# A change to a kernel

A Trainium2 kernel in raw Bass. Each change is traced through the code before it is run; then its result is given, and at the end why.

## The inputs

From the reference program:

~~~python
D_MODEL = 2048
BATCH = 1
SEQ = 1024
DEPTH = 1
CHUNK = 64
EPS = 1e-6
NEG_INF = -1e30
A_HEADS = 6
A_DK = 128
A_DV = 128
A_QF = A_HEADS * A_DK
A_WIDTH = A_HEADS * A_DV
B_HEADS = 5
B_DH = 128
B_WIDTH = B_HEADS * B_DH
B_PREV_CHUNKS = 8
B_BAND = B_PREV_CHUNKS + 1
REL_CLIP = 128
C_HEADS = 5
C_DK = 64
C_DV = 128
C_QK = C_HEADS * C_DK
C_WIDTH = C_HEADS * C_DV
ROPE_BASE = 10000.0
D_MIX = A_WIDTH + B_WIDTH + C_WIDTH
SPLIT_SIZES = (A_QF, A_QF, A_WIDTH, A_WIDTH,
               B_WIDTH, B_WIDTH, B_WIDTH, B_WIDTH,
               C_QK, C_QK, C_WIDTH, C_WIDTH)
D_IN = 2 * A_QF + 2 * A_WIDTH + 4 * B_WIDTH + 2 * C_QK + 2 * C_WIDTH
kernel_name = "hybrid_hgrn2_bandattn_retention"
_drawn_inputs = setup_inputs
def setup_inputs(seed: int = 0) -> dict:
    key = jax.random.key(seed)
    ks = jax.random.split(key, 8)
    x = jax.random.normal(ks[0], (BATCH, SEQ, D_MODEL), jnp.float32)
    w_in = jax.random.normal(ks[1], (DEPTH, D_MODEL, D_IN), jnp.float32) * D_MODEL ** -0.5
    norm_gain = 1.0 + 0.05 * jax.random.normal(ks[2], (DEPTH, D_MODEL), jnp.float32)
    lb_logits = 0.5 * jax.random.normal(ks[3], (DEPTH, A_QF), jnp.float32)
    hgrn_norm_gain = 1.0 + 0.05 * jax.random.normal(ks[4], (DEPTH, A_DV), jnp.float32)
    rel_bias = 0.1 * jax.random.normal(ks[5], (DEPTH, B_HEADS, 2 * REL_CLIP + 1), jnp.float32)
    w_out = jax.random.normal(ks[6], (DEPTH, D_MIX, D_MODEL), jnp.float32) * D_MIX ** -0.5
    final_gain = 1.0 + 0.05 * jax.random.normal(ks[7], (D_MODEL,), jnp.float32)
    return {"x": x, "w_in": w_in, "norm_gain": norm_gain, "lb_logits": lb_logits,
            "hgrn_norm_gain": hgrn_norm_gain, "rel_bias": rel_bias, "w_out": w_out,
            "final_gain": final_gain}
def setup_inputs(seed=0):
    import zlib
    import numpy as np
    out = dict(_drawn_inputs(seed))
    spreads = {}
    factors = {'hgrn_norm_gain': 3.414, 'rel_bias': 29.628}
    for name, (base, spread) in spreads.items():
        noise = np.random.default_rng([zlib.crc32(name.encode()), seed]).standard_normal(out[name].shape)
        drawn = base * np.exp(spread * noise) if base else spread * noise
        out[name] = __import__('jax').numpy.asarray(drawn.astype(out[name].dtype))
    for name, factor in factors.items():
        out[name] = (out[name] * factor).astype(out[name].dtype)
    return out
~~~

## The kernel

This version passes the check below. Parts that the changes do not touch are left out, as marked.

~~~python
from contextlib import ExitStack
import numpy as np
import concourse.bass as bass
from concourse import mybir
F32 = mybir.dt.float32
F32R = mybir.dt.float32r
I8 = mybir.dt.int8
ALU = mybir.AluOpType
ACT = mybir.ActivationFunctionType
AX_X = mybir.AxisListType.X
P = 128
D_MODEL, SEQ = 2048, 1024
# ... lines 13 to 15 left out
BLK = SEQ // P
HALF = 512
# ... lines 18 to 20 left out
A_HEADS, A_DK = 6, 128
# ... lines 22 to 59 left out
YSLOTS = 4
LEVELS = [64, 32, 16, 8, 4, 2, 1]
NL = len(LEVELS)
NM = NL - 1
# ... lines 64 to 70 stand in the diff
M0_C, M1_C = M0_B + B_HEADS * B_M0, M1_B + B_HEADS * B_M1
PARTS_C = A_HEADS * A_PARTS
M0_O = M0_C + C_HEADS * C_M0
def shape_tables():
# ... lines 75 to 80 left out
    start = np.ones((P, HALF), np.float32)
    start[:, ::P] = 0
    half = C_DK // 2
    freq = np.float32(10000.0) ** (-np.linspace(0.0, 1.0, half, dtype=np.float32))
    ang = np.arange(SEQ, dtype=np.float32)[:, None] * freq[None, :].astype(np.float32)
# ... lines 86 to 97 left out
def build(nc, xT, wi, w, wo, gain, lbl, hgain, relb, fgain, ident_d, level_d, start_d, rot_d, dec_d, outT):
    y_dram = nc.dram_tensor("y_scratch", (UNITS, P, SEQ), F32, kind="Internal").ap()
    z_dram = nc.dram_tensor("z_scratch", (TO, P, SEQ), F32, kind="Internal").ap()
    rel_dram = nc.dram_tensor("rel_scratch", (B_HEADS, BAND + P), F32, kind="Internal").ap()
    with ExitStack() as ctx:
        def sb(name, shape, dt=F32):
            return ctx.enter_context(nc.sbuf_tensor(name, shape, dt))
        def sem(name):
            return ctx.enter_context(nc.semaphore(name))
# ... lines 107 to 110 left out
        row = 4 * SEQ
        at = next_at()
        mv_hi = sb("mv_hi", [P, KB, SEQ], F32R)
        mv_lo = sb("mv_lo", [P, KB, SEQ], F32R)
        raws = over("raws", [P, RAWS, HALF], at + HK * row)
        sum_sq = [over(f"sum_sq{n}", [P, HALF], at + (HK + RAWS // 2) * row + n * row // 2) for n in range(2)]
        y_in = over("y_in", [P, YSLOTS, SEQ], at + (KB + HK) * row)
        acc_in = over("acc_in", [P, 2 * KB, SEQ], at)
# ... lines 119 to 123 left out
        arena = sb("arena", [P, 16, SEQ])
        in_hi = [over(f"in_hi{t}", [P, HK, HALF], arena_at + 8 * t * row, F32R) for t in range(2)]
        in_lo = [over(f"in_lo{t}", [P, HK, HALF], arena_at + (8 * t + 4) * row, F32R) for t in range(2)]
        x_first = over("x_first", [P, HK, HALF], arena_at + 8 * row)
        sq_first = over("sq_first", [P, HK, HALF], arena_at + 12 * row)
        rstd_at = next_at()
        rstd = sb("rstd", [P, SEQ])
# ... lines 131 to 133 left out
        part_hi = sb("part_hi", [P, HALF], F32R)
        part_lo = sb("part_lo", [P, HALF], F32R)
        stage = sb("stage", [P, SEQ])
        x_even = over("x_even", [P, SEQ], part_at)
        x_entry = [x_even, stage]
        in_raws = [over(f"in_raw{m}", [P, HALF], (at + 15 * row, at + 31 * row, rstd_at)[m // 2] + m % 2 * row // 2)
# ... lines 140 to 153 left out
        arena_r = over("arena_r", [P, 16, SEQ], arena_at, F32R)
        def arr(n):
            return arena[:, n, :]
        ones_f32 = stage[:, 0:P]
        def blocks(n):
            return arena[:, n, :].rearrange("p (c t) -> p c t", c=BLK)
        T2, GATE, VT, V, Y, ST, KDT, QE = range(8)
        K, LV1, LV0, B, T3, T1, Q, SC = range(8, 16)
# ... lines 162 to 173 left out
        def half(n):
            return slice(n * HALF, n * HALF + HALF)
# ... lines 176 to 195 left out
        prj = [ctx.enter_context(nc.psum_tensor(f"prj{n}", [P, SEQ], F32)) for n in range(2)]
        mix = [ctx.enter_context(nc.psum_tensor(f"mix{n}", [P, SEQ], F32)) for n in range(2)]
        def bank(s):
            return prj[(s // 2) % 2][:, half(s % 2)]
        def mixb(n):
            return mix[n][:, :].rearrange("p (c t) -> p c t", c=BLK)
# ... lines 202 to 232 left out
        filled = [sem("mix0_filled"), sem("mix1_filled")]
# ... lines 234 to 242 left out
        rstd_ready = sem("rstd_ready")
# ... lines 244 to 247 left out
        silu_sig = sem("silu_sig")
        silu_done = sem("silu_done")
# ... lines 250 to 258 left out
        k_ready = sem("k_ready")
# ... lines 260 to 266 left out
        qe_exp = sem("qe_exp")
        qe_ready = sem("qe_ready")
        kd_diff = sem("kd_diff")
        kd_exp = sem("kd_exp")
        kd_ready = sem("kd_ready")
        end_ready = sem("end_ready")
        state_ready = sem("state_ready")
# ... lines 274 to 280 stand in the diff
        y_stored = sem("y_stored")
        bias_in = sem("bias_in")
        bias_ready = sem("bias_ready")
# ... lines 284 to 410 left out
        def _(sp):
# ... lines 412 to 450 left out
            def store_tile(g):
                sp.wait_ge(tile_evicted, g - IN_TILES + 1)
                sp.dma_start(z_dram[g], stage[:]).then_inc(z_stored, 16)
# ... lines 454 to 541 left out
            sp.wait_ge(filled[1], M1_C + C_M1 * C_HEADS)
# ... lines 543 to 584 left out
        def _(pool):
# ... lines 586 to 588 left out
            nc.gpsimd.tensor_tensor(ones[:], ones_f32, ones_f32, ALU.mult).then_inc(ones_ready, 1)
# ... lines 590 to 605 left out
            for n in range(IN_GRANULES, W0 + 2 * OPEN):
                q, done = wslot(n), n - IN_GRANULES
                pool.wait_ge(w_in[q], 16 * (done // NG + 1))
                nc.gpsimd.tensor_scalar(w_hi[q][:], w_sum[q][:], 1.0, None, ALU.mult).then_inc(w_hi_done, 1)
# ... lines 610 to 620 left out
        def _(pe):
# ... lines 622 to 636 left out
            def project(g, stages):
# ... lines 638 to 642 left out
                for k in range(KB):
# ... lines 644 to 648 left out
                    for wt, mv in ((w_hi, mv_hi), (w_hi, mv_lo), (w_lo, mv_hi)):
                        for side in range(2):
                            last = nc.tensor.matmul(
                                prj[pair][:, half(side)], wt[wslot(q)][:, kk, :], mv[:, k, half(side)],
# ... lines 653 to 658 left out
            def fill(n, before):
                if not (isinstance(before, int) and before == 0):
                    pe.wait_ge(drained[n], before)
            def transposes(n, src, wait, value, before):
                pe.wait_ge(const_in, 112)
                pe.wait_ge(wait, value)
                fill(n, before)
                for c in range(BLK):
                    last = nc.tensor.transpose(mixb(n)[:, c, :], blocks(src)[:, c, :], ident[:])
                last.then_inc(filled[n], 1)
            def a_vtr(u):
                return transposes(0, VT, z2_in, 16 * (u + 1), A_M0 * u + 4)
            def part_sums(out, use):
# ... lines 672 to 689 stand in the diff
                    m = n % 2
                    pe.wait_ge(lv_ready, 2 * (NM * u + n + 1))
                    fill(m, (A_M0 * u + n // 2) if m == 0 else (A_M1 * u + 1 + n // 2))
                    size = LEVELS[n]
                    for c in range(BLK):
                        if n < WIDE:
                            for early in range(0, P, 2 * size):
                                late = early + size
                                out_row = early + size * (c % 2)
                                last = nc.tensor.matmul(
                                    mixb(m)[out_row:out_row + size, c, late:late + size],
                                    blocks(LV[n % 2])[:, c, early:early + size],
                                    blocks(LV[n % 2])[:, c, late:late + size], start=True, stop=True)
                        else:
                            for at in range(0, P, ROWS):
                                part = blocks(LV[n % 2])[:, c, at:at + ROWS]
                                last = nc.tensor.matmul(mixb(m)[at:at + ROWS, c, at:at + ROWS], part, part,
                                                        start=True, stop=True)
                    last.then_inc(filled[m], 1)
                return stage
            def a_kdtr(u):
                def stage():
                    transposes(1, T3, kd_ready, u + 1, A_M1 * u + 4)
                    a_vtr(u)
                return stage
            def a_state(u):
                def stage():
                    pe.wait_ge(drained[1], A_M1 * u + 5)
                    pe.wait_ge(drained[0], A_M0 * u + 5)
                    for c in range(BLK - 1):
                        last = nc.tensor.matmul(mixb(1)[:, c, :], blocks(KDT)[:, c, :],
                                                blocks(V)[:, c, :], start=True, stop=True)
                    last.then_inc(filled[1], 1)
                return stage
            def a_out(u):
                def stage():
                    pe.wait_ge(drained[1], A_M1 * u + 6)
                    pe.wait_ge(qe_ready, u + 1)
                    fill(0, A_M0 * u + 5)
                    for c in range(BLK):
                        last = nc.tensor.matmul(mixb(0)[:, c, :], blocks(V)[:, c, :],
                                                blocks(SC)[:, c, :], start=True, stop=(c == 0))
                        if c > 0:
                            last = nc.tensor.matmul(mixb(0)[:, c, :], blocks(ST)[:, c, :],
                                                    blocks(QE)[:, c, :], start=False, stop=True)
                    last.then_inc(filled[0], 1)
                return stage
            def sum_squares(n, use, half, before):
                def stage():
                    cols = slice(half * HALF, half * HALF + HALF)
                    if half == 0:
                        fill(n, before)
                    last = part_sums(mix[n][:, cols], use + half)
# ... lines 743 to 749 stand in the diff
                nk = max(2, min(p + 1, B_BAND))
                first, out_at = max(p, nk - 1) + 1 - nk, score_at(p)
                cuts = [0, nk * P] if nk < B_BAND else [0, 3 * P, nk * P]
                for lo, hi in zip(cuts, cuts[1:]):
                    keys = slice(first * P + lo, first * P + hi)
                    for wt, mv in ((BQH, BKH), (BQH, BK), (BQ, BKH)):
                        last = nc.tensor.matmul(
                            mix[0][:, out_at + lo:out_at + hi], arena_r[:, wt, p * P:p * P + P],
                            arena_r[:, mv, keys], start=(wt == BQH and mv == BKH), stop=(wt == BQ))
                last.then_inc(filled[0], 1)
            def b_ptr(i, p):
                pe.wait_ge(p_ready, BLK * i + p + 1)
                fill(1, M1_B + B_M1 * i + 2 * p)
                nk = min(p + 1, B_BAND)
                for j in range(nk):
                    last = nc.tensor.transpose(mixb(1)[:, j, :], blocks(BP[p % 2])[:, j, :], ident[:])
                last.then_inc(filled[1], 1)
            def b_pv(i, p):
                fill(1, M1_B + B_M1 * i + 2 * p + 1)
                nk = min(p + 1, B_BAND)
                for j in range(nk):
                    last = nc.tensor.matmul(mixb(1)[:, 5, :], blocks(V)[:, p + 1 - nk + j, :],
                                            blocks(BT[p % 2])[:, j, :], start=(j == 0),
                                            stop=(j == nk - 1))
                last.then_inc(filled[1], 1)
            def b_visit(i, n):
                def stage():
                    if n >= 2:
                        b_pv(i, n - 2)
                    if n < BLK:
                        b_scores(i, n)
                    if 1 <= n <= BLK:
                        b_ptr(i, n - 1)
                return stage
# ... lines 784 to 789 left out
            def c_scores(i):
                def stage():
                    pe.wait_ge(c_k, i + 1)
                    pe.wait_ge(c_rot, i + 1)
                    fill(1, M1_C + C_M1 * i + 1)
                    for c in range(BLK):
                        last = nc.tensor.matmul(mixb(1)[:, c, :], blocks(CK)[:, c, :],
                                                blocks(CQK)[:, c, :], start=True, stop=True)
                    last.then_inc(filled[1], 1)
                return stage
            def c_state(i):
                def stage():
                    pe.wait_ge(drained[1], M1_C + C_M1 * i + 1)
                    fill(0, M0_C + C_M0 * i + 1)
                    kt = arena[:, CKT, 0:BLK * C_DK].rearrange("p (c k) -> p c k", c=BLK)
                    for c in range(BLK - 1):
                        last = nc.tensor.matmul(mixb(0)[0:C_DK, c, :], kt[:, c, :],
                                                blocks(V)[:, c, :], start=True, stop=True)
                    last.then_inc(filled[0], 1)
                return stage
            def c_out(i):
                def stage():
                    pe.wait_ge(drained[0], M0_C + C_M0 * i + 2)
                    pe.wait_ge(c_qd, i + 1)
                    fill(1, M1_C + C_M1 * i + 2)
                    for c in range(BLK):
                        last = nc.tensor.matmul(mixb(1)[:, c, :], blocks(V)[:, c, :],
                                                blocks(CSC)[:, c, :], start=True, stop=(c == 0))
                        if c > 0:
                            last = nc.tensor.matmul(mixb(1)[:, c, :], blocks(CST)[:, c, :],
                                                    blocks(CQD)[:, c, :], start=False, stop=True)
                    last.then_inc(filled[1], 1)
                return stage
            def c_ss(i, half):
                return sum_squares(0, PARTS_C + 2 * i, half, M0_C + C_M0 * i + 2)
            def ones_product(n):
# ... lines 826 to 836 stand in the diff
            for st in range(OPEN, IN_STEPS):
                pe.wait_ge(in_acc_done, st - 3)
                for q in range(2):
# ... lines 840 to 845 left out
            def put(slot, *parts):
                before = stages[slot]
                def stage():
                    before()
                    for part in parts:
                        part()
# ... lines 852 to 859 stand in the diff
                put(b + 13, a_level(u, 4))
                put(b + 15, a_level(u, 5))
                put(b + 16, a_near(u))
                put(b + 17, a_kdtr(u))
                put(b + 18, a_state(u))
                put(b + 20, a_out(u))
                put(b + 22, a_ss(u, 0))
                put(b + 24 if u < A_HEADS - 1 else b + 23, a_ss(u, 1))
            for i in range(B_HEADS):
                b = B_FROM + B_EACH * i
                put(b, b_vtr(i))
                for n in range(BLK + 2):
                    put(b + 1 + n, b_visit(i, n))
            for i in range(C_HEADS - 1):
                b = C_AT[i]
                put(b, c_ktr(i), c_vtr(i))
                put(b + 1, c_scores(i))
                put(b + 2, c_state(i))
                put(b + 4, c_out(i))
                put(b + 5, c_ss(i, 0))
                put(b + 6, c_ss(i, 1))
            last_c = C_HEADS - 1
            for slot_at, part in ((223, c_ktr), (224, c_scores), (225, c_vtr), (227, c_state), (229, c_out)):
                put(slot_at, part(last_c))
            put(231, c_ss(last_c, 0))
# ... lines 885 to 910 left out
            def output_ss(n):
                pe.wait_ge(fsq_added, last_square[n] + 1)
                nc.tensor.matmul(mix[0][:, half(n)], ones[:].bitcast(F32), sum_sq[n][:], start=True,
# ... lines 914 to 922 left out
        def _(act):
# ... lines 924 to 934 left out
            def sigmoid_exp(m, at=T2):
                act.wait_ge(silu_clamped, m + 1)
                exp(arr(at), arr(at), scale=-1.0).then_inc(silu_exp, 1)
            def sigmoid_ln(m, at=T2):
                act.wait_ge(silu_exp, m + 1)
                ln(arr(at), arr(at), bias=1.0).then_inc(silu_log, 1)
            def sigmoid_inv(m, at=T2):
                act.wait_ge(silu_log, m + 1)
                exp(arr(at), arr(at), scale=-1.0).then_inc(silu_sig, 1)
            def sigmoid(m, at=T2):
                sigmoid_exp(m, at)
                sigmoid_ln(m, at)
                sigmoid_inv(m, at)
            def copy_v(fills):
                act.wait_ge(filled[0], fills)
                nc.scalar.activation(arr(V), mix[0][:], ACT.Copy).then_inc(drained[0], 1)
            def part_high(src):
                nc.scalar.activation(part_hi[:], src, ACT.Copy).then_inc(parts_hi, 1)
# ... lines 953 to 1010 left out
            def in_rms(n, nth):
                act.wait_ge(ss_ready, nth)
                inv_rms(mix[1][:, half(n)], mix[1][:, half(n)], D_MODEL, (rms_log, 1, nth)
                        ).then_inc(rstd_ready, 1)
# ... lines 1015 to 1025 left out
            def evict_until(slot):
                while pe_slot["next"] < DIRECT and 2 * NG * (pe_slot["next"] - IN_TILES + 1) <= slot:
# ... lines 1028 to 1032 left out
                    nc.scalar.activation(stage[:], prj[std_pair(g)][:], ACT.Copy).then_inc(tile_evicted, 1)
# ... lines 1034 to 1040 left out
            def a_z_second(u):
# ... lines 1042 to 1045 left out
                exp(arr(K), arr(T3), scale=-1.0).then_inc(z_sig, 1)
# ... lines 1047 to 1049 left out
            def qe_exp_of(u):
                act.wait_ge(b_ready, 2 * u + 2)
                exp(arr(QE), arr(B)).then_inc(qe_exp, 1)
                exp(end_dec[:, :], blocks(B)[:, :, P - 1]).then_inc(end_ready, 1)
# ... lines 1054 to 1070 left out
            for v in range(IN_STEPS):
# ... lines 1072 to 1082 left out
                if v == 6 * IN_PAIRS + 4:
                    act.wait_ge(w_used, 2 * 6 * IN_PAIRS)
                    load_z(0, K, z0_in)
# ... lines 1086 to 1096 left out
                    a_z_second(0)
                if v == 6 * IN_PAIRS + 9:
                    sigmoid(0, Q)
                if v == 6 * IN_PAIRS + 13:
# ... lines 1101 to 1108 stand in the diff
            load_z(2, VT, z2_in)
            qe_exp_of(0)
            h_high(13)
            def a_unit(u):
                b = A_FROM + A_EACH * u
                if u > 0:
                    a_z_first(u)
                    a_z_second(u)
                    sigmoid(2 * u, Q)
                    norm_first(0, A_M0 * u, 2 * u, u - 1)
# ... lines 1119 to 1136 stand in the diff
                evict_until(b + 6)
                for n in range(2, NM):
                    lv_exp_of(u, n)
# ... lines 1140 to 1144 left out
                exp(arr(LV0)[:, 0:HALF], arr(LV0)[:, 0:HALF]).then_inc(near_exp, 1)
                act.wait_ge(near_prod, 2 * u + 2)
                act.wait_ge(filled[1], A_M1 * u + 1)
                part_high(arr(LV0)[:, 0:HALF])
                load_z(4 * u + 4, K if u < A_HEADS - 1 else BQ, z0_in)
                if u == A_HEADS - 1:
                    load_z(TB + 1, BK, z3_in)
                act.wait_ge(silu_done, 2 * u + 2)
                load_z(4 * u + 5 if u < A_HEADS - 1 else TB + 3, T1, z1_in)
                evict_until(b + 13)
                act.wait_ge(filled[1], A_M1 * u + 5)
                nc.scalar.activation(arr(KDT), mix[1][:], ACT.Copy).then_inc(drained[1], 1)
                copy_v(A_M0 * u + 5)
                evict_until(b + 17)
                load_z(4 * u + 6, VT, z2_in)
            def norm_first(n_o, o_fills, gate, m):
                act.wait_ge(silu_done, gate)
                act.wait_ge(filled[n_o], o_fills)
                nc.scalar.activation(arr(T2), mix[n_o][:], ACT.Square).then_inc(osq_ready, 1)
                act.wait_ge(osq_ready, m + 1)
                part_high(arr(T2)[:, 0:HALF])
            def norm_second(first_used):
                act.wait_ge(first_part_used, first_used)
                part_high(arr(T2)[:, HALF:SEQ])
            def norm_ln(n_ss, ss_fills, stored):
                act.wait_ge(filled[n_ss], ss_fills)
                act.wait_ge(y_stored, stored)
                act.wait_ge(ones_ready, 2)
                ln(arr(Y), mix[n_ss][:], scale=1.0 / P, bias=eps_sb[:, 0:1]).then_inc(drained[n_ss], 1)
# ... lines 1174 to 1179 left out
                    nc.scalar.activation(arena_r[:, dst, :], arr(src), ACT.Copy).then_inc(bq_high, 1)
            for u in range(A_HEADS):
                a_unit(u)
# ... lines 1183 to 1189 stand in the diff
            def b_unit(i):
                if i > 0:
                    store_y(B0 + i - 1)
# ... lines 1193 to 1199 left out
                for n in range(BLK + 2):
# ... lines 1201 to 1216 left out
                    if 1 <= n <= BLK:
                        width = min(n, B_BAND) * P
                        act.wait_ge(filled[1], M1_B + B_M1 * i + 2 * n - 1)
                        nc.scalar.activation(arr(BT[(n - 1) % 2])[:, 0:width], mix[1][:, 0:width],
# ... lines 1221 to 1229 left out
                act.wait_ge(silu_done, 2 * A_HEADS + i + 1)
# ... lines 1231 to 1246 left out
            def c_unit(i):
# ... lines 1248 to 1253 left out
                else:
                    sigmoid(m)
                    act.wait_ge(filled[1], M1_C + C_M1 * i + 2)
# ... lines 1257 to 1266 left out
                norm_first(1, M1_C + C_M1 * i + 3, m + 1, A_HEADS + i)
                if not late:
                    scaled_k(i + 1)
# ... lines 1270 to 1276 stand in the diff
                if late:
                    store_y(UNITS - 2)
                    partner(i + 1)
# ... lines 1280 to 1293 left out
            act.wait_ge(filled[1], M1_C)
# ... lines 1295 to 1306 left out
            load_y(3)
            for n in range(4):
                first_hi(n)
# ... lines 1310 to 1316 stand in the diff
            norm_ln(0, M0_C + C_M0 * i + 3, 16 * UNITS)
            norm_exp(0, M0_C + C_M0 * i + 3)
            store_y(UNITS - 1)
            first_hi(HK - 1)
            def comb_high(idx):
                act.wait_ge(comb_sum, HK + idx + 1)
                if len(y_terms(idx)) == 2:
                    src = mix[0][:, half(idx % 2)]
# ... lines 1325 to 1341 left out
            def final_rms(n, done):
                act.wait_ge(fss_ready, done + 1)
                inv_rms(mix[0][:, half(n)], mix[0][:, half(n)], D_MODEL,
# ... lines 1345 to 1359 left out
        def _(dve):
# ... lines 1361 to 1365 left out
            def evict(g, dst):
                dve.wait_ge(w_used, std_used(g))
                return tt(arr(dst), prj[std_pair(g)][:], rstd[:], ALU.mult)
            def landed(t, dst, arrived, count):
# ... lines 1370 to 1372 left out
                return tt(arr(dst), arr(dst), rstd[:], ALU.mult)
            def silu_clamp(m, at=T2):
                ts(arr(at), arr(T1), -SAFE, None, ALU.max).then_inc(silu_clamped, 1)
# ... lines 1376 to 1379 left out
            def silu_finish(m, dst, scale, at=T2):
                dve.wait_ge(silu_sig, m + 1)
                stt(out=arr(dst), in0=arr(T1), scalar=scale, in1=arr(at), op0=ALU.mult,
                    op1=ALU.mult).then_inc(silu_done, 1)
            def states(m, n, rows, st, fills, decay):
                dve.wait_ge(filled[n], fills)
                for c in range(BLK - 1):
                    cur = blocks(st)[0:rows, c + 1, :]
                    inc = mixb(n)[0:rows, c, :]
                    if c == 0:
                        new = nc.vector.tensor_copy(cur, inc)
                    else:
                        dve.wait_ge(state_ready, (BLK - 2) * m + c)
                        new = stt(out=cur, in0=blocks(st)[0:rows, c, :], scalar=decay(c), in1=inc,
                                  op0=ALU.mult, op1=ALU.add)
# ... lines 1395 to 1398 left out
            def first_lo_of(i):
                dve.wait_ge(in_comb_hi, i + 1)
                stt(out=in_lo[0][:, i, :], in0=x_first[:, i, :], scalar=gain_sb[:, i:i + 1],
                    in1=in_hi[0][:, i, :].bitcast(F32), op0=ALU.mult, op1=ALU.subtract).then_inc(in_comb_lo, 1)
# ... lines 1403 to 1406 left out
            def in_comb_add(idx):
                if len(in_terms(idx)) == 2:
# ... lines 1409 to 1412 left out
                    stt(out=mix[0][:, half(e)], in0=x_entry[e][:, half(0)], scalar=gain_sb[:, k:k + 1],
                        in1=mix[0][:, half(e)], op0=ALU.mult, op1=ALU.add if sign > 0 else ALU.subtract
                        ).then_inc(in_sum, 1)
            def in_comb_low(idx):
# ... lines 1417 to 1419 left out
                if len(in_terms(idx)) == 2:
                    new = tt(out, mix[0][:, half(e)], hi, ALU.subtract)
                else:
                    k = HK * in_terms(idx)[0][0] + idx % HK
                    new = stt(out=out, in0=x_entry[e][:, half(0)], scalar=gain_sb[:, k:k + 1], in1=hi,
                              op0=ALU.mult, op1=ALU.subtract)
                new.then_inc(in_comb_lo, 1)
            def in_add_square(q):
# ... lines 1428 to 1435 left out
                if q in (0, HK):
                    new = nc.vector.tensor_copy(mix[1][:, half(n)], square)
                elif q == sum_done[n]:
                    new = tt(square, mix[1][:, half(n)], square, ALU.add)
                else:
                    new = tt(mix[1][:, half(n)], mix[1][:, half(n)], square, ALU.add)
                new.then_inc(in_sq_added, 1)
            def in_accumulate(st):
# ... lines 1444 to 1447 left out
                for c, sign in IN_PRODUCTS[j][4]:
                    out = in_acc(p, c)
                    if j < 2:
                        last = (nc.vector.tensor_copy(out, bank(st)) if sign > 0
                                else ts(out, bank(st), -1.0, None, ALU.mult))
# ... lines 1453 to 1455 left out
            def in_scale(k):
                v, p, c = spills[k]
                dve.wait_ge(rstd_ready, 2)
                dve.wait_ge(in_acc_done, v + 1)
                out = in_acc(p, c)
                by = rstd[:, half(c[1])] if v == IN_STEPS - 1 else mix[1][:, half(c[1])]
                if v == IN_STEPS - 1:
                    dve.wait_ge(rstd_ready, 3)
                tt(out, out, by, ALU.mult).then_inc(in_scaled, 1)
            def h_low(s):
                k = H_ROWS[s]
                dve.wait_ge(h_hi, s + 1)
                stt(out=mv_lo[:, k, :], in0=x_row(k), scalar=gain_sb[:, k:k + 1],
                    in1=mv_hi[:, k, :].bitcast(F32), op0=ALU.mult, op1=ALU.subtract).then_inc(h_lo, 1)
# ... lines 1470 to 1478 left out
            def bounds():
# ... lines 1480 to 1482 left out
                tt(lb_all[:, 2, :], lb_all[:, 0, :], lb_all[:, 1, :], ALU.mult).then_inc(start_dve, 1)
# ... lines 1484 to 1486 left out
                ts(lb_all[:, 1, :], lb_all[:, 0, :], -1.0, 1.0, ALU.mult, ALU.add).then_inc(start_dve, 1)
# ... lines 1488 to 1490 left out
            def lv_diff_of(u, n):
                size = LEVELS[n]
                if n >= 2:
                    m = n % 2
                    dve.wait_ge(filled[m], (A_M0 * u + n // 2) if m == 0 else (A_M1 * u + 1 + n // 2))
                b, lv = lv_view(B, size), lv_view(LV[n % 2], size)
                ref = b[:, :, 0, size - 1:size].to_broadcast([P, SEQ // (2 * size), size])
                tt(lv[:, :, 1, :], b[:, :, 1, :], ref, ALU.subtract).then_inc(lv_diff, 1)
                tt(lv[:, :, 0, :], ref, b[:, :, 0, :], ALU.subtract).then_inc(lv_diff, 1)
# ... lines 1500 to 1505 stand in the diff
                tt(lv[:, :, 0, :], lv[:, :, 0, :], lv_view(K, size)[:, :, 0, :],
                   ALU.mult).then_inc(lv_ready, 1)
            def near_diff_of(u):
                dve.wait_ge(filled[0], A_M0 * u + 3)
                b = lv_view(B, 1)
                tt(arr(LV0)[:, 0:HALF], b[:, :, 1, 0], b[:, :, 0, 0], ALU.subtract).then_inc(near_diff, 1)
            def near_mult(u):
                dve.wait_ge(near_exp, u + 1)
                near = arr(LV0)[:, 0:HALF]
                tt(near, near, lv_view(Q, 1)[:, :, 1, 0], ALU.mult).then_inc(near_prod, 1)
                dve.wait_ge(near_prod, 2 * u + 1)
                tt(near, near, lv_view(K, 1)[:, :, 0, 0], ALU.mult).then_inc(near_prod, 1)
            def part_low(src, use):
                dve.wait_ge(parts_hi, use + 1)
                tt(part_lo[:], src, part_hi[:].bitcast(F32), ALU.subtract).then_inc(parts_split, 1)
            def near_drain(u):
                dve.wait_ge(filled[0], A_M0 * u + 4)
                dve.wait_ge(drained[1], A_M1 * u + 4)
                nc.vector.memset(wait_pad[:], 0.0)
                odd = blocks(SC).rearrange("p c (t two) -> p c t two", two=2)[:, :, :, 1]
                mask = level[:, NM - WIDE:NM - WIDE + 1, 1::2].to_broadcast([P, BLK, P // 2])
                nc.vector.copy_predicated(odd, mask, mix[0][:, 0:HALF].rearrange(
                    "p (c t) -> p c t", c=BLK)).then_inc(drained[0], 1)
            def lv_drain(u, n):
                m, size = n % 2, LEVELS[n]
                dve.wait_ge(filled[m], (A_M0 * u + 1 + n // 2) if m == 0 else (A_M1 * u + 2 + n // 2))
                dve.wait_ge(drained[1 - m], (A_M1 * u + 1 + n // 2) if m == 0 else (A_M0 * u + 1 + n // 2))
                if n < WIDE:
                    for early in range(0, P, 2 * size):
                        late = early + size
                        for odd in range(2):
                            row = early + size * odd
                            last = nc.vector.tensor_copy(blocks(SC)[early:early + size, odd::2, late:late + size],
                                                         mixb(m)[row:row + size, odd::2, late:late + size])
# ... lines 1540 to 1543 left out
                nc.vector.copy_predicated(blocks(SC), mask, mixb(m)).then_inc(drained[m], 1)
            def a_head(u):
                nc.vector.tensor_copy(lb_now[:], lb_all[:, :, u:u + 1]).then_inc(lb_copied, 1)
                dve.wait_ge(z0_in, 16 * (u + 1))
                ts(arr(LV1), arr(K), -SAFE, None, ALU.max).then_inc(z_clamped, 1)
                dve.wait_ge(z_clamped, u + 1)
                ts(arr(LV0), arr(K), SAFE, 0.0, ALU.add, ALU.min).then_inc(z_under, 1)
                dve.wait_ge(z1_in, 16 * (2 * u + 1))
                silu_clamp(2 * u, Q)
            def a_logf(u):
# ... lines 1554 to 1556 left out
                stt(out=arr(LV0), in0=arr(LV0), scalar=lb_now[:, 2, :], in1=arr(B), op0=ALU.mult,
# ... lines 1558 to 1560 left out
                tt(arr(LV0), arr(LV0), arr(T3), ALU.subtract).then_inc(logf_ready, 1)
            def a_key(u):
                dve.wait_ge(z_sig, u + 1)
                stt(out=arr(K), in0=arr(LV1), scalar=lb_now[:, 1, :], in1=arr(K), op0=ALU.mult,
                    op1=ALU.mult).then_inc(k_ready, 1)
            def a_scan(u):
                dve.wait_ge(logf_ready, u + 1)
                for half in range(2):
                    cols = slice(half * HALF, half * HALF + HALF)
                    nc.vector.tensor_tensor_scan(arr(B)[:, cols], scan_mask[:], arr(LV0)[:, cols], 0.0,
                                                 ALU.mult, ALU.add).then_inc(b_ready, 1)
            def kd_diff_of(u):
                dve.wait_ge(b_ready, 2 * u + 2)
# ... lines 1574 to 1589 stand in the diff
                if u > 0:
                    a_logf(u)
                    a_key(u)
                    a_scan(u)
# ... lines 1594 to 1613 stand in the diff
                    if n + 2 < NM:
                        lv_diff_of(u, n + 2)
                    if n == 4:
                        near_diff_of(u)
# ... lines 1618 to 1623 left out
                        dve.wait_ge(z1_in, 16 * (2 * u + 2))
                        silu_clamp(2 * u + 1)
                    if n + 2 < NM:
                        lv_mult(u, n + 2)
# ... lines 1628 to 1634 stand in the diff
                dve.wait_ge(end_ready, u + 1)
                states(u, 1, P, ST, A_M1 * u + 6, lambda c: end_dec[:, c:c + 1])
            def a_finish_out(u):
                scale_y(u, u, 2 * u + 2, 0, A_M0 * u + 6, hgain_sb[:, 0:1])
            def rms_y(u, m, n, scale):
                dve.wait_ge(orms_ready, m + 1)
                stt(out=arr(Y), in0=mix[n][:], scalar=scale, in1=arr(Y), op0=ALU.mult,
                    op1=ALU.mult).then_inc(drained[n], 1)
            def gate_y(gate, n, o_drain):
                dve.wait_ge(drained[n], o_drain)
                dve.wait_ge(silu_done, gate)
                tt(arr(Y), arr(Y), arr(GATE), ALU.mult).then_inc(y_ready, 1)
# ... lines 1647 to 1661 left out
            for v in range(IN_STEPS):
# ... lines 1663 to 1675 left out
                if 1 <= v < OPEN:
                    for q in range(3 * v - 3, min(3 * v, HK)):
                        in_add_square(q)
# ... lines 1679 to 1685 stand in the diff
                    if sp_of[0] == v:
                        in_scale(k)
                if v in h_at:
# ... lines 1689 to 1696 left out
                if v == 6 * IN_PAIRS + 11:
                    a_scan(0)
                if v == 6 * IN_PAIRS + 12:
# ... lines 1700 to 1706 stand in the diff
            for u in range(A_HEADS):
                a_unit(u)
            def b_block(i, p):
                nk = min(p + 1, B_BAND)
                w, m = nk * P, p % 2
                dve.wait_ge(filled[0], M0_B + B_M0 * i + 2 + p)
                if p >= 2:
                    dve.wait_ge(filled[1], M1_B + B_M1 * i + 2 * p - 3)
                stt(out=arr(BP[m])[:, 0:w], in0=mix[0][:, score_at(p):score_at(p) + w], scalar=B_DH ** -0.5,
                    in1=bias[:, 0:w][:, ::-1], op0=ALU.mult, op1=ALU.add).then_inc(drained[0], 1)
# ... lines 1717 to 1722 left out
                ts(arr(BP[m])[:, 0:w], arr(BP[m])[:, 0:w], row_inv[:, m, :], None,
                   ALU.mult).then_inc(p_ready, 1)
            def b_out(i, p):
                if p == 0:
                    dve.wait_ge(y_stored, 16 * (B0 + i) + 16)
                dve.wait_ge(filled[1], M1_B + B_M1 * i + 2 * p + 2)
                nc.vector.tensor_copy(blocks(Y)[:, p, :], mixb(1)[:, 5, :]).then_inc(drained[1], 1)
# ... lines 1730 to 1740 left out
            def b_unit(i):
# ... lines 1742 to 1763 left out
                dve.wait_ge(silu_done, 2 * A_HEADS + i + 1)
                dve.wait_ge(drained[1], M1_B + B_M1 * (i + 1))
                tt(arr(Y), arr(Y), arr(GATE), ALU.mult).then_inc(y_ready, 1)
            landed(TB + 2, VT, z2_in, A_HEADS + 1).then_inc(v_ready, 1)
            b_qk(0)
            part_low(arr(T2)[:, 0:HALF], PARTS_C - 2)
            b_low(0)
            part_low(arr(T2)[:, HALF:SEQ], PARTS_C - 1)
# ... lines 1772 to 1786 left out
            def rotate(i):
                dve.wait_ge(c_partner, 4 * i + 4)
                tt(arr(T3), arr(T3), arr(CSIN), ALU.mult).then_inc(c_sin, 1)
                tt(arr(CQK), arr(CQK), arr(CCOS), ALU.mult).then_inc(c_cos, 1)
# ... lines 1791 to 1793 left out
            def q_decay(i):
                dve.wait_ge(c_rot, i + 1)
                dve.wait_ge(cdec_in, 16 * i + 16)
                if i > 0:
                    dve.wait_ge(filled[1], M1_C + C_M1 * i)
                tt(blocks(CQD), blocks(CQK), dec[:, None, P:2 * P].to_broadcast([P, BLK, P]),
                   ALU.mult).then_inc(c_qd, 1)
            def key_decay(i):
                dve.wait_ge(filled[1], M1_C + C_M1 * i + 1)
                ts(arena[:, CKT, 0:BLK * C_DK].rearrange("p (c k) -> p c k", c=BLK),
                   mixb(1)[:, :, C_DK:P], dec[:, 2 * P:2 * P + 1], C_DK ** -0.5, ALU.mult,
                   ALU.mult).then_inc(drained[1], 1)
            def score_decay(i):
                dve.wait_ge(filled[1], M1_C + C_M1 * i + 2)
                tt(blocks(CSC), mixb(1), dec[:, None, 0:P].to_broadcast([P, BLK, P]),
                   ALU.mult).then_inc(drained[1], 1)
# ... lines 1810 to 1918 left out
            def scale_half(n, first, end):
                dve.wait_ge(fin_rstd, 2 - n)
                for t in range(first, end):
                    out = acc(t // 2, (t % 2, n))
                    stt(out=out, in0=out, scalar=fgain_sb[:, t:t + 1], in1=mix[0][:, half(n)],
                        op0=ALU.mult, op1=ALU.mult).then_inc(out_ready, 1)
# ... lines 1925 to 1939 left out
def layouts(x, w_in, norm_gain, lb_logits, hgrn_norm_gain, rel_bias, w_out, final_gain):
    sizes = [A_HEADS * A_DK] * 4 + [B_HEADS * B_DH] * 4 + [C_HEADS * C_DK] * 2 + [C_HEADS * P] * 2
    at = np.concatenate([[0], np.cumsum(sizes)])
# ... lines 1943 to 1976 left out
~~~

## The check

Each version is built for the chip and then run in the instruction-level simulator with its race detector on. The run must end, and the outputs must be finite and agree with the reference within bounds. A version can fail by a data race, a semaphore race, a deadlock, NaN or inf, wrong values, a read of memory that it has not written, or a refusal by the build. The simulator fills memory that was never written with NaN and refuses most reads of bytes that still belong to an earlier tile.

## Change 1, to the kernel above

~~~diff
--- before.py
+++ after.py
@@ -64,7 +64,7 @@
 WIDE = 2
 ROWS = 32
 A_M0, A_M1 = 6, 7
-A_PARTS = 5
+A_PARTS = 3
 B_M0, B_M1 = 1 + BLK, 2 * BLK
 C_M0, C_M1 = 3, 3
 M0_B, M1_B = A_HEADS * A_M0, A_HEADS * A_M1
@@ -274,7 +274,6 @@
         parts_hi = sem("parts_hi")
         parts_split = sem("parts_split")
         first_part_used = sem("first_part_used")
-        diag_prod = sem("diag_prod")
         osq_ready = sem("osq_ready")
         orms_ready = sem("orms_ready")
         y_ready = sem("y_ready")
@@ -672,18 +671,23 @@
                 pe.wait_ge(parts_split, use + 1)
                 nc.tensor.matmul(out, ones[:], part_hi[:], start=True, stop=False)
                 return nc.tensor.matmul(out, ones[:], part_lo[:], start=False, stop=True)
-            def a_diag(u, side):
+            def a_diag(u):
                 def stage():
-                    if side == 0:
-                        pe.wait_ge(rstd_ready, 3)
-                        fill(1, A_M1 * u)
-                    last = part_sums(mix[1][:, half(side)], A_PARTS * u + side)
-                    last.then_inc(first_part_used if side == 0 else filled[1], 1)
+                    pe.wait_ge(rstd_ready, 3)
+                    pe.wait_ge(k_ready, u + 1)
+                    pe.wait_ge(silu_done, 2 * u + 1)
+                    fill(1, A_M1 * u)
+                    for c in range(BLK):
+                        for at in range(0, P, ROWS):
+                            last = nc.tensor.matmul(mixb(1)[at:at + ROWS, c, at:at + ROWS],
+                                                    blocks(K)[:, c, at:at + ROWS], blocks(Q)[:, c, at:at + ROWS],
+                                                    start=True, stop=True)
+                    last.then_inc(filled[1], 1)
                 return stage
             def a_near(u):
                 def stage():
                     fill(0, A_M0 * u + 3)
-                    part_sums(mix[0][:, 0:HALF], A_PARTS * u + 2).then_inc(filled[0], 1)
+                    part_sums(mix[0][:, 0:HALF], A_PARTS * u).then_inc(filled[0], 1)
                 return stage
             def a_level(u, n):
                 def stage():
@@ -743,7 +747,7 @@
                     last.then_inc(first_part_used if half == 0 else filled[n], 1)
                 return stage
             def a_ss(u, half):
-                return sum_squares(1, A_PARTS * u + 3, half, A_M1 * u + 6)
+                return sum_squares(1, A_PARTS * u + 1, half, A_M1 * u + 6)
             def b_scores(i, p):
                 pe.wait_ge(bq_low, 2 * i + 2)
                 fill(0, M0_B + B_M0 * i + 1 + p)
@@ -826,11 +830,6 @@
                 pe.wait_ge(in_sq_added, sum_done[n] + 1)
                 nc.tensor.matmul(mix[1][:, half(n)], ones[:].bitcast(F32), stage[:, half(1)], start=True,
                                  stop=True).then_inc(ss_ready, 1)
-            def a_diag_level(u):
-                def stage():
-                    a_diag(u, 1)()
-                    a_level(u, 0)()
-                return stage
             pe.wait_ge(ones_ready, 3)
             for n in range(2 * OPEN):
                 in_product(n, range(GRAN * (n // OPEN), GRAN * (n // OPEN) + GRAN))
@@ -852,8 +851,8 @@
                 stages[slot] = stage
             for u in range(A_HEADS):
                 b = A_FROM + A_EACH * u
-                put(b + 6, a_diag(u, 0))
-                put(b + 8, a_diag_level(u))
+                put(b + 7, a_diag(u))
+                put(b + 8, a_level(u, 0))
                 put(b + 9, a_level(u, 1))
                 put(b + 11, a_level(u, 2))
                 put(b + 12, a_level(u, 3))
@@ -1101,8 +1100,6 @@
                     kd_exp_of(0)
                     lv_exp_of(0, 0)
             act.wait_ge(in_comb_lo, HK + IN_COMBS)
-            act.wait_ge(diag_prod, 1)
-            part_high(arr(SC)[:, 0:HALF])
             lv_exp_of(0, 1)
             h_high(12)
             act.wait_ge(w_used, IN_GRANULES)
@@ -1119,18 +1116,14 @@
                     kd_exp_of(u)
                     qe_exp_of(u)
                     lv_exp_of(u, 0)
-                    norm_second(2 * u)
+                    norm_second(u)
                     norm_ln(1, A_M1 * u, 16 * u)
-                    act.wait_ge(diag_prod, u + 1)
-                    part_high(arr(SC)[:, 0:HALF])
                     norm_exp(1, A_M1 * u)
                     evict_until(b + 4)
                 act.wait_ge(silu_done, 2 * u + 1)
                 load_z(4 * u + 3, T1, z1_in)
                 if u > 0:
                     lv_exp_of(u, 1)
-                act.wait_ge(first_part_used, 2 * u + 1)
-                part_high(arr(SC)[:, HALF:SEQ])
                 if u == 0:
                     h_high(14)
                     h_high(15)
@@ -1183,7 +1176,7 @@
             norm_first(0, M0_B, 2 * A_HEADS, A_HEADS - 1)
             load_bias(0)
             b_high(0)
-            norm_second(2 * A_HEADS)
+            norm_second(A_HEADS)
             norm_ln(1, M1_B, 16 * A_HEADS)
             norm_exp(1, M1_B)
             evict_until(A_FROM + A_EACH * A_HEADS + 4)
@@ -1270,7 +1263,7 @@
                     if i < C_HEADS - 3:
                         act.wait_ge(silu_done, m + 1)
                         load_z(TC + 3 * i + 5, T1, z1_in)
-                norm_second(2 * A_HEADS + i + 1)
+                norm_second(A_HEADS + i + 1)
                 norm_ln(0, M0_C + C_M0 * i + 3, 16 * (C0 + i) + 16)
                 norm_exp(0, M0_C + C_M0 * i + 3)
                 evict_until(b + 6)
@@ -1310,7 +1303,7 @@
             for n in range(4, HK):
                 load_y(n)
             norm_first(1, M1_C + C_M1 * i + 3, m, A_HEADS + i)
-            norm_second(2 * A_HEADS + i + 1)
+            norm_second(A_HEADS + i + 1)
             sigmoid(m, GATE)
             for n in range(4, HK - 1):
                 first_hi(n)
@@ -1500,6 +1493,7 @@
             def lv_mult(u, n):
                 size = LEVELS[n]
                 lv = lv_view(LV[n % 2], size)
+                dve.wait_ge(silu_done, 2 * u + 1)
                 dve.wait_ge(lv_exp, NM * u + n + 1)
                 tt(lv[:, :, 1, :], lv[:, :, 1, :], lv_view(Q, size)[:, :, 1, :],
                    ALU.mult).then_inc(lv_ready, 1)
@@ -1574,16 +1568,13 @@
                 dve.wait_ge(k_ready, u + 1)
                 ends = blocks(B)[:, :, P - 1:P].to_broadcast([P, BLK, P])
                 tt(blocks(T3), ends, blocks(B), ALU.subtract).then_inc(kd_diff, 1)
-            def a_diag_prod(u):
+            def a_query(u):
                 silu_finish(2 * u, Q, A_DK ** -0.5, Q)
-                dve.wait_ge(silu_done, 2 * u + 1)
-                if u > 0:
-                    dve.wait_ge(filled[0], A_M0 * u)
-                tt(arr(SC), arr(Q), arr(K), ALU.mult).then_inc(diag_prod, 1)
             def kd_mult(u):
                 dve.wait_ge(kd_exp, u + 1)
                 tt(arr(T3), arr(T3), arr(K), ALU.mult).then_inc(kd_ready, 1)
             def qe_mult(u):
+                dve.wait_ge(silu_done, 2 * u + 1)
                 dve.wait_ge(qe_exp, u + 1)
                 tt(arr(QE), arr(QE), arr(Q), ALU.mult).then_inc(qe_ready, 1)
             def a_unit(u):
@@ -1594,20 +1585,20 @@
                     kd_diff_of(u)
                     part_low(arr(T2)[:, 0:HALF], A_PARTS * u - 2)
                     lv_diff_of(u, 0)
-                    a_diag_prod(u)
+                    a_query(u)
                     part_low(arr(T2)[:, HALF:SEQ], A_PARTS * u - 1)
                     lv_diff_of(u, 1)
                     qe_mult(u)
-                    part_low(arr(SC)[:, 0:HALF], A_PARTS * u)
                     kd_mult(u)
                     lv_mult(u, 0)
                     a_finish_out(u - 1)
-                part_low(arr(SC)[:, HALF:SEQ], A_PARTS * u + 1)
                 lv_mult(u, 1)
                 if u == 0:
                     h_low(14)
                     h_low(15)
                 dve.wait_ge(filled[1], A_M1 * u + 1)
+                if u > 0:
+                    dve.wait_ge(filled[0], A_M0 * u)
                 tt(blocks(SC), mixb(1), ident[:, None, :].to_broadcast([P, BLK, P]),
                    ALU.mult).then_inc(drained[1], 1)
                 for n in range(NM):
@@ -1628,7 +1619,7 @@
                     if n == 4:
                         near_mult(u)
                         silu_finish(2 * u + 1, GATE, 1.0)
-                        part_low(arr(LV0)[:, 0:HALF], A_PARTS * u + 2)
+                        part_low(arr(LV0)[:, 0:HALF], A_PARTS * u)
                 near_drain(u)
                 if u < A_HEADS - 1:
                     a_head(u + 1)
@@ -1679,7 +1670,6 @@
                 if v == IN_STEPS - 1:
                     dve.wait_ge(w_split, IN_GRANULES)
                     nc.vector.tensor_copy(rstd[:], mix[1][:]).then_inc(rstd_ready, 1)
-                    part_low(arr(SC)[:, 0:HALF], 0)
                     lv_mult(0, 0)
                 in_accumulate(v)
                 for k, sp_of in enumerate(spills):
@@ -1700,7 +1690,7 @@
                     kd_diff_of(0)
                     lv_diff_of(0, 0)
                 if v == 6 * IN_PAIRS + 13:
-                    a_diag_prod(0)
+                    a_query(0)
                     lv_diff_of(0, 1)
             h_low(12)
             h_low(13)
~~~

### Trace

1. The hunks, in order.
   - `A_PARTS` goes from 5 to 3, which also changes `PARTS_C`, from 30 to 18.
   - Semaphore `diag_prod` is dropped.
   - PE `a_diag(u, side)` becomes `a_diag(u)`: fp32 32x32 matmuls of K by Q into mix[1]. `a_near` takes part number `A_PARTS * u`.
   - `a_ss` takes `A_PARTS * u + 1`.
   - `a_diag_level` is removed. Slots: b+7 runs diag, b+8 runs level 0.
   - ACT: two `part_high` calls on SC go, with waits on `diag_prod` and `first_part_used`. The `norm_second` arguments change in four places.
   - DVE: `lv_mult` and `qe_mult` gain `silu_done` waits. `a_diag_prod` becomes `a_query`, without the SC product. Three SC `part_low` calls go. The wait on `filled[0]` moves in front of the write of SC.

2. New operands. `mixb(1)[at:at + ROWS, c, at:at + ROWS]` takes `blocks(K)[:, c, at:at + ROWS]` and the same columns of Q, with at = 0, 32, 64, 96 and c = 0..7. Both operands are F32 views of `arena` on 128 partitions. The output starts at a 32-aligned partition and is 32 columns wide, inside one bank (four c blocks of 128 fp32 make 2 KiB). This is the shape of the `else` branch of `a_level`. Entry (s, t) is the sum over partitions of K[p,s]·Q[p,t]; on the diagonal that is q·k, the sum the ones product gave. Q carries the scale `A_DK ** -0.5` from `silu_finish` in both versions. The operands are legal and the value is right.

3. Off-diagonal data. The drain is `tt(blocks(SC), mixb(1), ident[...], ALU.mult)` and reads all 1024 columns on all partitions, yet PE now writes only the diagonal 32x32 blocks. Can the rest be NaN, so that 0·NaN stays NaN?
   - u=0: `nc.vector.tensor_copy(mix[1][:, half(n)], square)` wrote both halves, `in_rms` rewrote them with inverse rms values, and `rstd` is copied from them. They are finite.
   - u=1: the last earlier fill is `a_ss(0, ...)`, whose two `part_sums` calls cover `mix[1][:, cols]` for both halves on all partitions. They are finite sums of squares. u=5 is the same.
   - `start=True` clears written bits over bank x quadrant. The Trainium skill's PSUM page says that only bits are cleared, and that unwritten bytes keep old data readable by VectorE.
   
   Stale finite values times 0 give 0. SC is thus zero off the diagonal, as the partial copies of levels 0 and 1 need. Also, a later start in the same bank does not erase an earlier c block, since every product is a single start/stop group. The question closes.

4. Readiness of K and Q for PE. `a_diag` waits `k_ready` u+1 and `silu_done` 2u+1. `a_key` increments `k_ready` once per unit. `silu_done` receives 2u from earlier units, then `a_query(u)`, then the gate's `silu_finish(2 * u + 1, ...)`, so 2u+1 means that Q is written. For u=0 the values are 1 and 1, for u=5 they are 6 and 11. Both increments sit on the producing instruction.

5. Overwrite of K and Q while PE still reads. K: ACT issues `load_z(4 * u + 4, K ...)` after `act.wait_ge(filled[1], A_M1 * u + 1)`, which is the increment of `a_diag(u)`. For u=2 this is 15: 14 from two units plus diag. At u=5 the same wait precedes the loads to BQ and BK. Q: `a_head(u + 1)` runs `silu_clamp(2 * u, Q)` on DVE, after DVE passed `dve.wait_ge(filled[1], A_M1 * u + 1)` before the SC multiply. Both are covered.

6. DVE readers of Q. The removed block held `dve.wait_ge(silu_done, 2 * u + 1)`, which mattered because the VectorE page denies that program order makes a same-engine read-after-write safe. Now `lv_mult` and `qe_mult` each wait for it before reading Q. `near_mult` follows several `lv_mult` calls on the same queue. For u=0 `lv_mult(0, 0)` at the last step comes after `a_query(0)` at 6*IN_PAIRS+13, so the wait is met. K's readers follow `kd_diff_of`, with its `k_ready` wait.

7. SC reuse. The removed product waited `filled[0]` at A_M0*u, meaning `a_out(u-1)` had read SC. That wait now precedes the multiply, the first SC write of the unit. Count for filled[0] per unit: levels 0, 2, 4, near, V transpose, out = 6 = A_M0. Good. For u=0 slot 15 lies under `in_lo[1]`; the first write now follows `filled[1]` >= 1, from PE, after its entry products in program order, and matmuls complete in order.

8. Part numbering. New sequence: near(0) = 0, ss(0) = 1, 2, near(1) = 3, ss(1) = 4, 5, ..., ss(5) = 16, 17. DVE for u=1 uses `A_PARTS * u - 2` = 1 and 2, then 3 for near. B uses `PARTS_C - 2` = 16 and 17. C uses 18+2i in `c_ss`; C's `part_low` lines are left out. ACT order is near(0), T2 halves, near(1), the same.

9. Reuse of part_hi and part_lo after the removed waits. Before near(u), the last user is ss second half of u-1; ACT waited for filled[1] >= 7u in `norm_ln`. Before the first T2 half, the last user is near(u-1); `norm_first` waits filled[0] >= 6u, past near's increment. Before the second half, `norm_second(u)` waits `first_part_used`. Only ss half 0 now increments it: u after ss(u-1). A ends with 6 = A_HEADS; C head i gives 6+i+1. All four edited arguments agree. part_lo is written after the matching `parts_hi`, so it inherits these guards. `x_even` shares part_hi: ACT still waits `in_comb_lo` at HK + IN_COMBS before near(0).

10. Bank access to mix[1]. `fill(1, A_M1 * u)` waits for seven drains per earlier unit: diag, levels 1, 3, 5, K transpose, state, norm_ln. For u=0 `rstd_ready` 3 is kept, after the copy to rstd. The reader of the diag block waits filled[1] 7u+1, and level 1 waits drained[1] >= 7u+1 before refilling. No overlap.

11. Possible deadlock. DVE before the diag wait needs `lv_exp` for level 1, and ACT there needs `silu_done`, `evict_until(b + 4)` and the previous ss. PE reaches those slots before b+7. a_diag needs `a_query`, which DVE runs before its wait on filled[1]. The removed `diag_prod` wait on ACT before `lv_exp_of(0, 1)` is not needed for ordering parts, and no printed line still names `diag_prod`. No cycle appears.

12. Weighing. Parts, counters and guards agree at the first, a middle and the last unit. The riskiest new access is the full read of mix[1] over stale blocks; it closes on the full earlier writes by the rms path and `sum_squares`, with the start flag clearing only bits. The second is PE's late read of K, closed by ACT's existing wait on `filled[1]`. The forecast is a pass, with residual risk in left-out lines such as C's part numbers.

Verdict before the run: it passes the check (chance of passing: 88 in 100).

### Result

The version passed the check. It also gave the right result on a Trainium2 chip.

## Why change 1 passed

A near version failed with a data race:

~~~text
RaceCondition: Single-core race (core 0)
READ(arena) without proper synchronization with prior op WRITE(arena) which is DVE instruction #626, but this READ is only synchronized with DVE instructions through #625.
Prior Instruction I-18656 : DVE TensorScalarPtr wait:S[silu_sig]>=3 out=[dt.float32@arena_set+14336:[[16384, 128], [1, 1024]]] in=[dt.float32@arena_set+13312:[[16384, 128], [1, 1024]], 0.08838834764831845, dt.float32@arena_set+14336:[[16384, 128], [1, 1024]]] op0=AluOpType.mult reverse0=False op1=AluOpType.mult reverse1=False apply_transpose=False is_tensor_scalar_addr=False is_scalar_tensor_tensor=True is_tensor_tensor_scan=False negate_second_output=False  update:S[silu_done]++1
[cut]
~~~

From that version to this one:

~~~diff
--- before.py
+++ after.py
@@ -1575,4 +1575,5 @@
                 tt(arr(T3), arr(T3), arr(K), ALU.mult).then_inc(kd_ready, 1)
             def qe_mult(u):
+                dve.wait_ge(silu_done, 2 * u + 1)
                 dve.wait_ge(qe_exp, u + 1)
                 tt(arr(QE), arr(QE), arr(Q), ALU.mult).then_inc(qe_ready, 1)
~~~

The change could most easily have broken at the readers of Q on VectorE. The old `a_diag_prod` finished Q in place, ran `dve.wait_ge(silu_done, 2 * u + 1)`, then formed `tt(arr(SC), arr(Q), arr(K), ALU.mult)`. That one wait also protected every later Q reader on the queue. `a_query` keeps only the write, so the wait must stand before the next readers. For u > 0 the next one is `qe_mult(u)`, ahead of `lv_mult(u, 0)`.

The near version differs by one line, the wait in `qe_mult`. Its message names the write: `wait:S[silu_sig]>=3`, output at 14336, which is 14 x 1024, slot Q. So m = 2, that is `silu_finish(2 * u, ...)` with u = 1. The reader is cut off; since only the wait in `qe_mult` differs and `lv_mult` has its own, it is `tt(arr(QE), arr(QE), arr(Q), ALU.mult)`. In this check the same-engine read after write needs a wait or an explicit drain; the VectorE skill page says that the DRAIN does not make one safe. The message reports this pair as not synchronized.

The full read of mix[1], now partly over blocks that PE no longer writes, holds too: earlier sums, or for u = 0 the inverse rms values, left finite data there, and the identity mask turns stale blocks into zero.

The trace in hindsight. The forecast was right. Step 6 decided it: it found the removed `silu_done` wait and its replacements in `lv_mult` and `qe_mult`, the second of which is the line the near version lacks. Step 12 ranked the stale-block read and PE's late read of K as the riskiest and did not list it.

Step 1 is false at "two `part_high` calls on SC go": three go, one after the startup loop, one for the first half under u > 0 and one for the second half.

The result settles the doubt over C's part numbers in step 12 and the cycle question in step 11. Steps 8 and 10 rested partly on left-out lines, C's `part_low` calls and the state drains; in step 6 the place of `qe_mult(0)` is not printed.

To carry over. When a VectorE instruction between an in-place write and its later readers is removed, check that the semaphore wait it carried is placed again before the first remaining reader on that engine.
